# A change to a kernel

A Trainium2 kernel in raw Bass. Each change is traced through the code before it is run; then its result is given, and at the end why.

## The inputs

From the reference program:

~~~python
D_MODEL = 1024
BATCH = 1
SEQ = 512
DEPTH = 2
DEC_BATCH = 8
DEC_SEQ = 4
PAST_LEN = 256
PAGE_SIZE = 128
N_A = DEPTH // 2
N_B = DEPTH - N_A
MEM_TOKENS = 256
MEM_HEADS = 4
MEM_HEAD_DIM = D_MODEL // 16
MEM_WIDTH = MEM_HEADS * MEM_HEAD_DIM
MIX_WIDTH = D_MODEL - MEM_WIDTH
POOL_WINDOWS = (2, 4, 8, 16)
POOL_GROUPS = len(POOL_WINDOWS)
GROUP_WIDTH = MIX_WIDTH // POOL_GROUPS
POOL_HIST = max(POOL_WINDOWS) - 1
DIFF_HEAD_DIM = 64
DIFF_HEADS = MIX_WIDTH // (2 * DIFF_HEAD_DIM)
DIFF_V_DIM = 2 * DIFF_HEAD_DIM
D_FF = 4 * D_MODEL
ROPE_THETA = 10000.0
Q_BLOCK = 128
RMS_EPS = 1e-6
NEG_INF = -1e30
kernel_name = "yoco_pool_diffattn_mem_decoder_step"
~~~

The reference program's inputs, by name, type and shape:

~~~text
x_prompt: float32 [1, 512, 1024]
x_sample: float32 [8, 4, 1024]
state_pool: float32 [1, 8, 15, 768]
cache_mem_k: float32 [2, 8, 256, 4, 64]
cache_mem_v: float32 [2, 8, 256, 4, 64]
cache_k: float32 [20, 128, 6, 2, 64]
cache_v: float32 [20, 128, 6, 128]
page_table: int32 [8, 2]
mem_prompt: float32 [1, 256, 1024]
norm1: float32 [2, 1024]
norm2: float32 [2, 1024]
final_norm: float32 [1024]
kv_norm: float32 [1024]
mem_norm: float32 [1024]
w_in: float32 [2, 1024, 1024]
w_out: float32 [2, 1024, 1024]
w_mem_k: float32 [2, 1024, 256]
w_mem_v: float32 [2, 1024, 256]
w_pool: float32 [1, 4, 192, 192]
pool_scale: float32 [1, 768]
w_k: float32 [1024, 768]
w_v: float32 [1024, 768]
lambda_q1: float32 [1, 64]
lambda_k1: float32 [1, 64]
lambda_q2: float32 [1, 64]
lambda_k2: float32 [1, 64]
subln: float32 [1, 128]
w_mlp1: float32 [2, 1024, 4096]
w_mlp2: float32 [2, 4096, 1024]
~~~

## The kernel

This version passes the check below. Parts that the changes do not touch are left out, as marked.

~~~python
import concourse.bass as bass
from concourse import mybir
from contextlib import ExitStack
import math
import numpy as np
D = 1024
P = 128
KT = D // P
PROMPT, REQS, STEPS = 512, 8, 4
SAMPLE = REQS * STEPS
TOK = PROMPT + SAMPLE
HALF = TOK // 2
# ... lines 13 to 34 left out
KQ = KT // 2
# ... lines 36 to 55 left out
G_MEM, G_IN0, G_MLP0, G_IN1, G_KV, G_MLP1, G_FINAL = range(7)
# ... lines 57 to 61 left out
GROUP = 40
# ... lines 63 to 79 left out
        for c in range(REQS // 2):
            heads.insert(DECODE_AT[c], ("decode", c, 0))
        items += heads
    return items
ITEMS = attention_items(0) + attention_items(1)
# ... lines 85 to 91 stand in the diff
    F32, F32R, I32 = mybir.dt.float32, mybir.dt.float32r, mybir.dt.int32
    ALU, ACT, AX = mybir.AluOpType, mybir.ActivationFunctionType, mybir.AxisListType
    ctx = ExitStack()
    with ctx:
        base = nc.sbuf_base
# ... lines 97 to 109 left out
        X = new("residual", [P, KT, TOK])
        a_at, b_at = take(8 * KT * TOK), take(8 * KT * TOK)
        A = place("operand_a", [P, 2, KT, TOK], F32R, a_at)
        B = place("operand_b", [P, 2, KT, TOK], F32R, b_at)
        z_at = take(4 * KT * TOK)
        Z = place("projected", [P, KT, TOK], F32, z_at)
# ... lines 116 to 122 left out
        rms = new("inv_rms", [P, TOK])
# ... lines 124 to 150 left out
        mixed_tokens = place("mixed_tokens", [P, 3, 2, KQ, HALF], F32R, kv_at)
        mixed_raw = place("mixed_tokens_raw", [P, 3, 2, KQ, HALF], F32, kv_at)
        up_a = place("up_weights_a", [P, 4, 2, D // 2], F32R, z_at)
        up_b_at = kv_at + 24 * KQ * HALF
# ... lines 155 to 172 left out
        def gain(g, k):
            return par[:, C_GAIN + g * KT + k:C_GAIN + g * KT + k + 1]
# ... lines 175 to 186 left out
        def sem(name):
            return ctx.enter_context(nc.semaphore(name))
# ... lines 189 to 215 left out
        decode_mixed, decode_copied = sem("decode_mixed"), sem("decode_copied")
        memdec_mixed, memdec_copied = sem("memdec_mixed"), sem("memdec_copied")
        sub_mean = sem("sub_mean")
        sub_root, sub_rms, sub_mm = sem("sub_root"), sem("sub_rms"), sem("sub_mm")
        sub_sample, sample_lo = sem("sub_sample"), sem("sample_lo")
# ... lines 221 to 227 stand in the diff
        tok_mixed, late_hi, late_lo = sem("tok_mixed"), sem("late_hi"), sem("late_lo")
        up_sum, up_hi, up_lo = sem("up_sum"), sem("up_hi"), sem("up_lo")
        up_done, up_copied, up_read = sem("up_done"), sem("up_copied"), sem("up_read")
        up_joined = sem("up_joined")
        even_done, even_out = sem("even_done"), sem("even_out")
# ... lines 233 to 237 left out
        class Order:
            def __init__(self, eng, s):
                self.eng, self.sem, self.n = eng, s, 0
            def step(self, ins):
                self.n += 1
                ins.then_inc(self.sem, 1)
            def settle(self):
                self.eng.wait_ge(self.sem, self.n)
            def chain(self, ins):
                self.step(ins)
                self.settle()
# ... lines 249 to 252 left out
        def half(hf):
            return slice(CUT, TOK) if hf else slice(0, CUT)
# ... lines 255 to 258 left out
        def half_rms(hf):
            return ps[:, 4 + hf, 0:half_cols(hf)]
# ... lines 261 to 276 left out
        def up_tokens(h2, q, r, kk):
            first, second = slice(0, HALF), slice(HALF, TOK)
            if q in (0, 1):
                return h2[:, r, kk, first if q == 0 else second]
            if q in (4, 5):
                return h2[:, r, KQ + kk, first if q == 4 else second]
            return mixed_tokens[:, {2: 0, 3: 1, 6: 2}[q], r, kk, :]
# ... lines 284 to 306 left out
        EARLY_DONE = FIRST_HEAD + ITEMS[FIRST_HEAD:].index(("diff", EARLY_HEADS - 1, QT - 1)) + 3
# ... lines 308 to 316 left out
        def _(sp):
            def load(u, first):
                s = u % RAW
                if not first:
                    sp.wait_ge(weight_lo, u - RAW + 1)
                n = unit_cols(u)
                sp.dma_start(raw[:, s, 0:n], weights[u][:, 0:n]).then_inc(raw_loaded[s], 16)
            def load_units(a, b):
# ... lines 325 to 328 left out
                if turns > 1:
                    with sp.Fori(0, turns) as t:
                        for s in range(RAW):
                            u = t * RAW + (a + s)
                            sp.wait_ge(weight_lo, u - RAW + 1)
                            sp.dma_start(raw[:, s, :], weights[u]).then_inc(raw_loaded[s], 16)
# ... lines 335 to 338 left out
            def load_mlp(u0):
                for n in range(PAIRS):
                    for c in range(2):
                        u, m = u0 + pair_unit(n) + c, 2 * n + c
                        sp.wait_ge(weight_lo, u - RAW + 1)
                        sp.dma_start(raw[:, u % RAW, :], weights[u0 + 2 * KT * (m // KT) + m % KT])\
# ... lines 345 to 349 left out
            def load_down(u0, d):
# ... lines 351 to 353 left out
                sp.wait_ge(weight_lo, u - RAW + 1)
                sp.dma_start(raw[:, u % RAW, :].rearrange("p (m c) -> p m c", m=2),
                             weights[m:m + 2, :, part].rearrange("m p c -> p m c")).then_inc(raw_loaded[u % RAW], 16)
            def load_chunks(n):
                at = DEC.index(n)
                if n == DEC[4]:
                    sp.wait_ge(k_roped, 1)
                    sp.wait_ge(q_roped, 1)
                c0 = chunk_of(n)
                for part, mem_part, pages_part, loaded, used in ((0, memK, cacheK, k_loaded, scored),
                                                                 (1, memV, cacheV, v_loaded, mixed)):
                    if at >= 1:
                        sp.wait_ge(used, DEC[at - 1] + 1)
                    for c in (c0, c0 + 1):
                        s = c % 2
                        kind, l, i = chunks[c]
                        if kind == "mem":
                            sp.dma_start(kv[:, s, part, 0:1024], mem_part[l, i]).then_inc(loaded[s], 16)
                        else:
                            for g in range(PAGES):
                                page = sp.value_load(pg[0:1, PAGES * i + g:PAGES * i + g + 1], min_val=0,
                                                     max_val=cacheK.shape[0] - 1)
                                sp.dma_start(kv[:, s, part, g * 768:(g + 1) * 768], pages_part[page])\
                                    .then_inc(loaded[s], 16)
            sp.dma_start(par[:, :], params).then_inc(par_loaded, 16)
            sp.dma_start(memX[:, 0:KT // 2, :], memT[:, 0:KT // 2, :]).then_inc(memx_loaded, 16)
            load_units(0, 1)
            sp.dma_start(memX[:, KT // 2:KT, :], memT[:, KT // 2:KT, :]).then_inc(memx_loaded_late, 16)
            load_units(1, 2)
            sp.dma_start(X[:, :, :], xT).then_inc(x_loaded, 16)
            load_units(2, 4)
            sp.dma_start(con[:, :], consts).then_inc(con_loaded, 16)
            sp.dma_start(pg[:, :], pages).then_inc(pg_loaded, 16)
            load_units(4, 12)
            sp.dma_start(histb[:, :, :, :], hist).then_inc(hist_loaded, 16)
            sp.wait_ge(norm_lo, KT)
            sp.wait_ge(sq_ready, KT)
# ... lines 391 to 395 left out
            sp.wait_ge(unit_done, U_MLP0 + pair_unit(PAIRS - 1) + 2)
# ... lines 397 to 400 left out
            sp.wait_ge(mixed, DEC[3] + 1)
            sp.dma_start(rope[:, :, :], ropes).then_inc(rope_loaded, 16)
            load_units(U_K + 3, U_OUT1 + HL)
            sp.wait_ge(pg_loaded, 16)
            for n in DEC[4:]:
                load_chunks(n)
# ... lines 407 to 413 stand in the diff
        def _(pe):
            def unit(u, j, act, kts=tuple(range(KT)), cols=TOK, ready=None, base_kt=0, first=False, mid=None, late=None):
                pe.wait_ge(weight_lo, u + 1)
                if not first:
                    pe.wait_ge(unit_out, u - PS + 1)
                n = cols // 2 if cols == TOK else cols
                for q, k in enumerate(kts):
                    if ready:
                        ready(k)
                    if mid and q == len(kts) // 2:
                        mid()
# ... lines 425 to 427 left out
                    for wr, ar in ((0, 0), (0, 1), (1, 0)):
                        for hf in range(cols // n):
# ... lines 430 to 433 left out
            def norm_sum(r, cols=TOK):
                pe.wait_ge(sq_summed, (KT - 1) * (r + 1))
                n = cols // 2 if cols == TOK else cols
                for hf in range(cols // n):
# ... lines 438 to 440 left out
            def final_norm(hf):
                pe.wait_ge(sq_summed, (KT - 1) * (R_FINAL + 1) - 1)
                pe.wait_ge(sq_ready, KT * (R_FINAL + 1) + hf)
                for c, t in enumerate(STAT_AT[hf]):
                    at = ps[:, 6 + hf, c:c + 1]
                    pe.matmul(at, sq_sum[:, t:t + P], ones[:, 0:1], start=True, stop=False)
                    mm = pe.matmul(at, SQ[:, (KT - 1) % 2, t:t + P], ones[:, 0:1], start=False, stop=True)
                mm.then_inc(norm_mm, 1)
            def final_spread(hf):
                pe.wait_ge(rms_ready, R_FINAL + hf + 1)
                for c, t in enumerate(STAT_AT[hf]):
                    new = c * P
                    skip = half(hf).start + new - t
                    mm = pe.matmul(ps[:, 4 + hf, new:new + P - skip], half_stats(hf)[:, c:c + 1].to_broadcast([P, P]),
                                   ident[:, skip:P], start=True, stop=True)
                mm.then_inc(rms_spread, 1)
            def normed(g):
                return lambda k: pe.wait_ge(norm_lo, KT * g + k + 1)
            def mlp(u0, h2, hidden, g, r, final=False):
                l = int(r == R_MLP1)
                def up_pair(n):
                    pair = pair_index(l, n)
                    for q in range(7):
# ... lines 464 to 481 left out
                        for kk in range(KQ):
                            if n == FIRST_DOWN and q == 2:
                                pe.wait_ge(tok_lo, KQ * l + kk + 1)
                            for wr, ar in ((0, 0), (0, 1), (1, 0)):
                                mm = pe.matmul(up_bank(UP_BANK[q]), up_split(q)[:, wr, lo_of(kk)],
                                               up_tokens(h2, q, ar, kk),
                                               start=(kk == 0 and wr == 0 and ar == 0),
                                               stop=(kk == KQ - 1 and wr == 1))
                        if q < SUMS:
# ... lines 491 to 499 stand in the diff
                        for wr, ar in ((0, 0), (0, 1), (1, 0)):
                            for bank, part in zip(at, cols):
                                mm = pe.matmul(ps[:, bank, 0:part.stop - part.start], w(wr),
                                               hidden[:, ar, 4 * (c % 2) + kk, part],
                                               start=(kk == 0 and wr == 0 and ar == 0),
                                               stop=(kk == KQ - 1 and wr == 1))
                    return mm
                tokens = (slice(0, HALF), slice(HALF, TOK))
                def down(d):
                    pe.wait_ge(weight_lo, u0 + down_unit(d) + 1)
                    if d:
                        pe.wait_ge(even_out, DOWNS * l + d)
                    else:
                        pe.wait_ge(unit_out, u0 + PLAIN)
                    down_rows(d, 0, tokens, (0, 1)).then_inc(even_done, 1)
# ... lines 515 to 525 stand in the diff
                    pe.wait_ge(weight_lo, u0 + j + 1)
                    pe.wait_ge(unit_out, u0 + j - PS + 1)
                    for k in PLAIN_ORDER:
                        if j == 0:
                            pe.wait_ge(norm_lo, KT * g + k + 1)
                        if j == 0 and k < KQ:
                            pe.wait_ge(late_lo, KQ * l + k + 1)
                        for wr, ar in ((0, 0), (0, 1), (1, 0)):
                            for hf in range(2):
                                act = hidden[:, ar, KQ + k, 0:HALF] if hf and k < KQ else h2[:, ar, k, tokens[hf]]
# ... lines 536 to 551 left out
            def scores(n):
# ... lines 553 to 561 left out
                if kind == "mem":
                    for hh in range(2):
                        lane = slice(64 * hh, 64 * hh + 64)
                        mm = pe.matmul(sc[:, hh, 0:MEM], Z[lane, 6 + a, i * P:(i + 1) * P], memKT[lane, l, a, :],
# ... lines 566 to 575 left out
                elif kind == "diff":
                    for j in range(2):
                        lane = slice(64 * j, 64 * j + 64)
                        pe.matmul(sc[:, j, 0:(i + 1) * P], Z[lane, a, i * P:(i + 1) * P],
# ... lines 580 to 672 left out
            def memdec_turn(n):
                pe.wait_ge(memdec_copied, MEMDEC.index(n) + 1)
# ... lines 675 to 678 left out
            def decode_turn(n):
                pe.wait_ge(decode_copied, DECODE.index(n) + 1)
# ... lines 681 to 713 left out
            def cat_ready(k):
                if k >= 6:
                    pe.wait_ge(cat_lo, 1)
                else:
                    pe.wait_ge(unit_out, U_POOL + POOL_OUT.index(k) + 1)
# ... lines 719 to 733 left out
            for j in range(KT):
                mid = (lambda: scores(0) if j == 2 else memory_step(0, 2 * (j - 3))) if j >= 2 else None
# ... lines 736 to 752 left out
            for j, o in enumerate(POOL_OUT):
                pair = o // 3
                kts = [3 * pair + k for k in ((0, 1), (0, 1, 2), (1, 2))[o % 3]]
                pe.wait_ge(mix_lo, max(POOL_TILES.index(k) for k in kts) + 1)
# ... lines 757 to 760 left out
            for j in range(KT):
                mid = (lambda: scores(L0_ITEMS) if j == 2 else memory_step(L0_ITEMS, 2 * (j - 3))) if j >= 2 else None
# ... lines 763 to 770 left out
            for j in range(MIXT):
                unit(U_K + j, j, B, ready=normed(G_KV) if j == 0 else None,
                     mid=(lambda: mix(FIRST_HEAD - 1)) if j == 0 else None)
# ... lines 774 to 835 left out
        def _(act):
            own = Order(act, act_order)
            def weight_high(u, s, turn_value, first=False):
# ... lines 839 to 842 left out
                act.activation(split[:, s % HL, 0, 0:n], raw[:, s, 0:n], ACT.Copy).then_inc(weight_hi, 1)
# ... lines 844 to 846 left out
            def norm_high(g, k, src, dst):
                act.activation(dst, src, ACT.Copy, scale=gain(g, k)).then_inc(norm_hi, 1)
            def square(r, k, src, cols):
                if k >= 2 or r:
                    act.wait_ge(sq_summed, (KT - 1) * r + (max(k - 2, 1) if k >= 2 else 0))
                act.activation(SQ[:, k % 2, 0:cols], src, ACT.Square).then_inc(sq_ready, 1)
# ... lines 853 to 863 left out
            def residual_tokens(u, k, r, dst, raw_tokens):
                act.wait_ge(unit_out, u + 1)
                act.wait_ge(tok_raw, KT * (r == R_MLP1) + k + 1)
                if k < KQ:
                    act.activation(dst[:, 0, k, 0:HALF], T[:, k, 0:HALF], ACT.Copy)
                    act.activation(dst[:, 0, k, HALF:TOK], raw_tokens[:, k, HALF:TOK], ACT.Copy).then_inc(norm_hi, 1)
                else:
                    act.activation(dst[:, 0, k, :], raw_tokens[:, k, :], ACT.Copy).then_inc(norm_hi, 1)
                square(r, k, X[:, k, :], TOK)
            def late_tokens(u0, hidden):
                act.wait_ge(unit_done, u0)
                for k in range(KQ):
                    act.activation(hidden[:, 0, KQ + k, 0:HALF], T[:, k, HALF:TOK], ACT.Copy).then_inc(late_hi, 1)
            def up_high(u0, i, n, q):
# ... lines 878 to 887 left out
                if q < SUMS:
                    if l or n > FIRST_DOWN:
                        act.wait_ge(up_done, pair * SUMS + (q + 1 - SUMS))
                    act.activation(up_split(q)[:, 0, :], up_source(q, s), ACT.Copy).then_inc(up_hi, 1)
                else:
                    if n > FIRST_DOWN:
                        act.wait_ge(unit_done, i * 16 + (u0 + pair_unit(n - 1) + 2))
                    act.activation(up_split(q)[:, 0, :], up_source(q, s), ACT.Copy).then_inc(weight_hi, 2)
            def mlp(u0, hidden, r, nr, gs):
                l = int(u0 == U_MLP1)
                def down_high(i, d):
# ... lines 899 to 901 left out
                    act.activation(split[:, d % HL, 0, :], raw[:, u % RAW, :], ACT.Copy).then_inc(weight_hi, 1)
# ... lines 903 to 917 left out
                def step(i, n):
                    more = n < PAIRS - 1
                    down_high(i, 2 * n - 4)
                    act.wait_ge(up_done, i * (4 * SUMS) + (pair_index(l, n) * SUMS + 1))
                    act.activation(up_part[:, 0, :], up_bank(BANK_A), ACT.Copy).then_inc(up_copied, 1)
                    down_high(i, 2 * n - 3)
                    for q in range(SUMS if more else 0):
                        if q == SUMS - 1:
                            hidden_high(i, n, 0)
                            hidden_high(i, n, 1)
                        up_high(u0, i, n + 1, q)
                    if more:
                        up_high(u0, i, n + 1, 6)
                    else:
                        hidden_high(i, n, 0)
                        hidden_high(i, n, 1)
                if l == 0:
                    act.wait_ge(pool_stored, 16)
                for k in range(KQ):
                    act.wait_ge(tok_mixed, KQ * l + k + 1)
                    act.activation(mixed_tokens[:, :, 0, k, :], mixed_raw[:, :, 1, k, :], ACT.Copy).then_inc(tok_hi, 1)
# ... lines 939 to 976 left out
            def items_copy(n):
# ... lines 978 to 982 left out
                cols = {"mem": 512, "memdec": 256, "diff": (i + 1) * P, "decode": 4 * GROUP}[kind]
# ... lines 984 to 986 left out
                act.activation(PT[n % 2][:, 0:cols], ps[:, t0, 0:cols], ACT.Copy).then_inc(copied, 1)
# ... lines 988 to 998 left out
            def head_high(h):
                act.wait_ge(sub_turned, h + 1)
                act.activation(A[:, 0, h, 0:PROMPT], ps[:, TURN_BANK[h], :], ACT.Copy, scale=gsub).then_inc(mix_hi, 1)
            def attention(n0, n1):
                items_exp(n0)
                for n in range(n0, n1 + 3):
# ... lines 1005 to 1012 left out
                    if n - 2 in DECODE:
                        act.wait_ge(decode_mixed, DECODE.index(n - 2) + 1)
                        act.activation(decode_rows(n - 2), ps[:, 7, 0:3 * P], ACT.Copy).then_inc(decode_copied, 1)
# ... lines 1016 to 1044 left out
            def memory_step(n0, at):
                items_copy(n0 + at)
                if n0 + at - 1 in MEMDEC:
                    n = n0 + at - 1
                    act.wait_ge(memdec_mixed, MEMDEC.index(n) + 1)
                    act.activation(memdec_rows(n), ps[:, 7, 0:MEM], ACT.Copy).then_inc(memdec_copied, 1)
                if at + 2 < L0_ITEMS:
                    items_exp(n0 + at + 2)
            def pool_line(q):
# ... lines 1054 to 1061 left out
                act.activation(ln[:, 16:16 + PROMPT], Z[:, o, 0:PROMPT], ACT.Copy).then_inc(line_ready, 1)
                act.activation(reqs[:, :, 0:HIST], histb[:, o, :, :], ACT.Copy).then_inc(line_ready, 1)
# ... lines 1064 to 1066 left out
            def pool_high(q):
                act.wait_ge(pooled, q + 1)
                act.activation(A[:, 0, POOL_TILES[q], :], T[:, 2 + q % 2, :], ACT.Copy).then_inc(mix_hi, 1)
            for j in range(KT):
# ... lines 1071 to 1077 left out
                if j == 1:
                    act.wait_ge(memv_turned, 1)
                    for l in range(2):
                        act.activation(memVt[:, l, :, :], ps[:, 6 + l, :].rearrange("p (k f) -> p k f", k=2), ACT.Copy)\
# ... lines 1082 to 1090 left out
            def mixed_high(j):
                o = POOL_OUT[j]
                act.wait_ge(unit_done, U_POOL + j + 1)
                act.activation(halves(B[:, 0, o, :]), unit_psum(j), ACT.Copy,
# ... lines 1095 to 1103 left out
            act.activation(B[:, 0, 6:8, :], Z[:, 6:8, :], ACT.Copy).then_inc(cat_hi, 1)
# ... lines 1105 to 1115 left out
            for j in range(KT):
# ... lines 1117 to 1125 left out
                norm_high(G_KV, j, X[:, j, :], B[:, 0, j, :])
# ... lines 1127 to 1130 left out
            for j in range(MIXT + 1):
                if j < MIXT - HL:
                    high(U_V + j + HL)
                if j == 0:
                    act.wait_ge(drained, FIRST_HEAD)
                    act.activation(A[:, 0, 6:8, :], Z[:, 6:8, :], ACT.Copy).then_inc(cat_hi, 1)
                if j >= 1:
                    h = j - 1
                    act.wait_ge(v_turned, h + 1)
                    own.step(act.activation(Vt[:, :, h * P:(h + 1) * P],
                                            ps[:, 4 + 2 * (h % 2), :].rearrange("p (t e) -> p t e", t=QT), ACT.Copy))
                    act.activation(Vn[:, h * P:(h + 1) * P], ps[0:SAMPLE, 5 + 2 * (h % 2), 0:P], ACT.Copy)\
# ... lines 1143 to 1146 left out
            own.step(act.activation(SQ[:, 0, 0:NS], small[0], ACT.Square))
            act.activation(SQ[:, 1, 0:NS].rearrange("p (h t) -> p h t", h=MIXT), Z[:, 0:MIXT, PROMPT:TOK], ACT.Square,
# ... lines 1149 to 1157 left out
            act.activation(A[:, 0, 0:MIXT, PROMPT:TOK], Z[:, 0:MIXT, PROMPT:TOK], ACT.Copy, scale=gsub)\
               .then_inc(mix_hi, 1)
            for j in range(KT):
                if j == KQ:
                    act.wait_ge(k_stored, 16)
                if j == KT - 1:
                    late_tokens(U_MLP1, A)
                    high(U_OUT1 + j + HL)
                residual_tokens(U_OUT1 + j, j, R_MLP1, B, B_raw)
                if j < KT - 1:
# ... lines 1168 to 1179 stand in the diff
            def weight_rest(u, s, first=False):
                dve.wait_ge(weight_hi, u + 1)
                n = unit_cols(u)
                dve.tensor_tensor(split[:, s % HL, 1, 0:n], raw[:, s, 0:n], split[:, s % HL, 0, 0:n].bitcast(F32),
                                  ALU.subtract).then_inc(weight_lo, 1)
# ... lines 1185 to 1187 left out
            def norm_rest(g, k, src, dst):
                dve.wait_ge(norm_hi, KT * g + k + 1)
                dve.scalar_tensor_tensor(out=dst[1], in0=src, scalar=gain(g, k), in1=dst[0].bitcast(F32),
                                         op0=ALU.mult, op1=ALU.subtract).then_inc(norm_lo, 1)
            def pair_of(op, k, cols=TOK):
                return op[:, 0, k, 0:cols], op[:, 1, k, 0:cols]
            def inverse(r):
                dve.wait_ge(root_ready, r + 1)
                t = rms_mem[:, :] if r == R_MEM else rms[:, :]
# ... lines 1197 to 1199 left out
            def add_residual(u, j, o):
                dve.wait_ge(unit_done, u + 1)
                dve.tensor_tensor(halves(X[:, o, :]), unit_psum(j), halves(X[:, o, :]), ALU.add).then_inc(unit_out, 1)
            def out_units(u0, g, dst, raw_tokens, l, hidden):
                for k in range(KT):
                    if k == KT - 1:
                        for kk in range(KQ):
                            dve.wait_ge(late_hi, KQ * l + kk + 1)
                            dve.tensor_tensor(hidden[:, 1, KQ + kk, 0:HALF], T[:, kk, HALF:TOK],
                                              hidden[:, 0, KQ + kk, 0:HALF].bitcast(F32), ALU.subtract)\
# ... lines 1210 to 1212 left out
                    at = T[:, k, :] if k < KQ else raw_tokens[:, k, :]
                    ins = dve.scalar_tensor_tensor(out=at, in0=X[:, k, :], scalar=gain(g, k), in1=rms[:, :],
                                                   op0=ALU.mult, op1=ALU.mult)
                    if k < KQ:
# ... lines 1217 to 1223 left out
                    kk = k - KQ
                    if k >= KQ:
                        if l and k == KQ:
                            dve.wait_ge(k_stored, 16)
                        dve.wait_ge(tok_raw, KT * l + k + 1)
                        t2, t3, t4 = (mixed_raw[:, c, 1, kk, :] for c in range(3))
                        own.chain(dve.tensor_tensor(t3, at[:, HALF:TOK], T[:, kk, HALF:TOK], ALU.subtract))
                        own.chain(dve.tensor_tensor(t2, t3, T[:, kk, 0:HALF], ALU.add))
                        dve.tensor_tensor(t4, at[:, 0:HALF], t2, ALU.subtract).then_inc(tok_mixed, 1)
                        dve.wait_ge(tok_mixed, KQ * l + kk + 1)
                    dve.wait_ge(norm_hi, KT * g + k + 1)
                    if k < KQ:
                        dve.tensor_tensor(dst[:, 1, k, 0:HALF], at[:, 0:HALF], dst[:, 0, k, 0:HALF].bitcast(F32),
                                          ALU.subtract)
                    lanes = slice(HALF if k < KQ else 0, TOK)
# ... lines 1239 to 1241 left out
            def up_rest(u0, i, n, q):
# ... lines 1243 to 1249 left out
                ins = dve.tensor_tensor(at[:, 1, :], up_source(q, u % RAW), at[:, 0, :].bitcast(F32), ALU.subtract)
# ... lines 1251 to 1254 left out
            def mlp(u0, r, g, dst):
# ... lines 1256 to 1261 left out
                def add_even(i, d):
                    k = 2 * (d % 4)
                    dve.wait_ge(even_done, i * 8 + (DOWNS * l + d + 1))
                    dve.tensor_tensor(halves(X[:, k, :]), ps[:, 0:2, 0:HALF], halves(X[:, k, :]), ALU.add)\
                        .then_inc(even_out, 1)
                def add_odd(i, d):
                    k = 2 * (d % 4) + 1
                    dve.wait_ge(unit_done, i * 16 + (u0 + down_unit(d) + 1))
                    dve.tensor_tensor(halves(X[:, k, :]), ps[:, 2:4, 0:HALF], halves(X[:, k, :]), ALU.add)\
                        .then_inc(unit_out, 1)
                def tokens_rest(kk):
                    dve.wait_ge(tok_hi, KQ * l + kk + 1)
                    dve.tensor_tensor(mixed_tokens[:, :, 1, kk, :], mixed_raw[:, :, 1, kk, :],
                                      mixed_tokens[:, :, 0, kk, :].bitcast(F32), ALU.subtract).then_inc(tok_lo, 1)
                def plain(j):
# ... lines 1277 to 1282 left out
                    dve.scalar_tensor_tensor(out=halves(T[:, j % 2, :]), in0=unit_psum(j), scalar=0.0,
                                             in1=halves(rms[:, :]), op0=ALU.max, op1=ALU.mult).then_inc(unit_out, 1)
# ... lines 1285 to 1290 left out
                def step(i, n):
                    more = n < PAIRS - 1
                    pair = pair_index(l, n)
                    s1, s16, s165 = (up_part[:, c, :] for c in range(3))
                    t1, t2 = T[:, 0, :], T[:, 1, :]
                    d0 = 2 * n - 4
                    def ahead(*qs):
                        for q in qs if more else ():
                            up_rest(u0, i, n + 1, q)
                    down_rest(i, d0)
                    dve.wait_ge(up_copied, i * 4 + (pair + 1))
                    dve.wait_ge(up_done, i * (4 * SUMS) + (pair * SUMS + 3))
                    dve.tensor_tensor(s16, up_bank(BANK_B), s1, ALU.add).then_inc(up_joined, 1)
                    dve.wait_ge(up_joined, i * 12 + (pair * 3 + 1))
                    dve.tensor_tensor(s165, up_bank(BANK_C), s16, ALU.add).then_inc(up_read, 1)
                    down_rest(i, d0 + 1)
                    dve.wait_ge(hid_lo, i * 8 + (DOWNS * l + 2 * n))
                    dve.wait_ge(up_read, i * 12 + (pair * 3 + 1))
                    dve.wait_ge(up_done, i * (4 * SUMS) + (pair * SUMS + 4))
                    dve.tensor_tensor(s16, up_bank(BANK_D), s16, ALU.add)
                    dve.tensor_tensor(t2[:, HALF:TOK], up_bank(BANK_D), s165, ALU.add).then_inc(up_read, 1)
                    ahead(0)
                    dve.wait_ge(up_done, i * (4 * SUMS) + (pair * SUMS + 5))
                    dve.tensor_tensor(t1[:, 0:HALF], up_bank(BANK_A), s1, ALU.add).then_inc(up_read, 1)
                    ahead(1)
                    dve.wait_ge(up_done, i * (4 * SUMS) + (pair * SUMS + 6))
                    dve.tensor_tensor(t1[:, HALF:TOK], up_bank(BANK_C), s165, ALU.add).then_inc(up_joined, 1)
                    dve.wait_ge(up_joined, i * 12 + (pair * 3 + 2))
                    dve.scalar_tensor_tensor(out=t1, in0=t1, scalar=0.0, in1=rms[:, :], op0=ALU.max,
                                             op1=ALU.mult).then_inc(unit_out, 1)
                    dve.wait_ge(unit_done, i * 16 + (u0 + pair_unit(n) + 2))
                    dve.tensor_tensor(t2[:, 0:HALF], up_bank(BANK_D), s16, ALU.add).then_inc(up_joined, 1)
                    dve.wait_ge(up_joined, i * 12 + (pair * 3 + 3))
                    dve.scalar_tensor_tensor(out=t2, in0=t2, scalar=0.0, in1=rms[:, :], op0=ALU.max,
                                             op1=ALU.mult).then_inc(unit_out, 1)
                    ahead(2, 3)
                    dve.wait_ge(unit_out, i * 16 + (u0 + pair_unit(n) + 2))
                    add_even(i, d0)
                    ahead(4)
                    add_odd(i, d0)
                    ahead(5)
                    add_even(i, d0 + 1)
                    ahead(6)
                    add_odd(i, d0 + 1)
# ... lines 1335 to 1359 left out
            def items_weight(n):
# ... lines 1361 to 1372 left out
                elif kind == "diff":
# ... lines 1374 to 1376 left out
                    ins = dve.scalar_tensor_tensor(out=pr[:, 0, 0:k], in0=pr[:, 1, 0:k], scalar=ratio[:, s:s + 1],
# ... lines 1378 to 1382 left out
            def items_bias(n):
# ... lines 1384 to 1395 left out
                if kind == "diff":
                    ins = dve.scalar_tensor_tensor(out=nb[:, s, :], in0=mx[:, s, :], scalar=-SCALE, in1=exp_shift,
# ... lines 1398 to 1431 left out
            def head_factors(k0, k1, roots):
                dve.wait_ge(sub_root, roots)
                own.chain(dve.reciprocal(rr2[:, k0:k1], rr[:, k0:k1]))
                dve.tensor_tensor(rr2[:, k0:k1], rr2[:, k0:k1], keep[:, k0:k1], ALU.mult).then_inc(sub_rms, 1)
# ... lines 1436 to 1567 left out
            for j in range(2, MIXT):
                rest(U_POOL + j + HL)
                mixed_rest(j)
                if j == 3:
                    dve.wait_ge(cat_hi, 1)
                    dve.tensor_tensor(B[:, 1, 6:8, :], Z[:, 6:8, :], B[:, 0, 6:8, :].bitcast(F32), ALU.subtract)\
# ... lines 1574 to 1579 left out
            for j in range(KT):
# ... lines 1581 to 1583 left out
                dve.tensor_tensor(halves(Z[:, IN_ORDER[1][j], :]), unit_psum(j), halves(rms[:, :]), ALU.mult)\
# ... lines 1585 to 1588 left out
                norm_rest(G_KV, j, X[:, j, :], pair_of(B, j))
# ... lines 1590 to 1592 left out
            for j in range(MIXT):
                dve.wait_ge(unit_done, U_K + j + 1)
                dve.tensor_tensor(halves(Kt[:, j, :]), unit_psum(j), halves(rms[:, :]), ALU.mult).then_inc(unit_out, 1)
                rest(U_K + j + HL)
            for j in range(MIXT):
# ... lines 1598 to 1600 left out
                dve.tensor_tensor(halves(T[:, j % TS, :]), unit_psum(j), halves(rms[:, :]), ALU.mult)\
# ... lines 1602 to 1606 left out
                for h in ([j] if j < 4 else [4, 5] if j == 4 else []):
                    own.step(dve.tensor_tensor(swap[:, h, :], swap[:, h, :], rope[:, 1, :], ALU.mult))
                    own.chain(dve.tensor_tensor(Kt[:, h, :], Kt[:, h, :], rope[:, 0, :], ALU.mult))
                    ins = dve.tensor_tensor(Kt[:, h, :], Kt[:, h, :], swap[:, h, :], ALU.add)
                if j == 4:
                    ins.then_inc(k_roped, 1)
                if j == 1:
                    dve.wait_ge(cat_hi, 2)
                    dve.tensor_tensor(A[:, 1, 6:8, :], Z[:, 6:8, :], A[:, 0, 6:8, :].bitcast(F32), ALU.subtract)\
                       .then_inc(cat_lo, 1)
            attention(FIRST_HEAD, len(ITEMS))
            zs = Z[:, 0:MIXT, PROMPT:TOK]
# ... lines 1619 to 1650 left out
            last = KT - 1
            def add_half(hf):
                dve.wait_ge(half_done, hf + 1)
                dve.tensor_tensor(X[:, last, half(hf)], ps[:, 2 * (last % PS) + hf, 0:half_cols(hf)], X[:, last, half(hf)],
                                  ALU.add).then_inc(half_added, 1)
            def inverse_half(hf):
                dve.wait_ge(root_ready, R_FINAL + hf + 1)
                dve.reciprocal(half_stats(hf), half_stats(hf)).then_inc(rms_ready, 1)
            def scale_rows(hf, k0, k1):
                dve.wait_ge(rms_spread, hf + 1)
                dve.wait_ge(half_added, hf + 1)
                for k in range(k0, k1):
                    dve.scalar_tensor_tensor(out=Z[:, k, half(hf)], in0=X[:, k, half(hf)], scalar=gain(G_FINAL, k),
# ... lines 1664 to 1675 stand in the diff
            def sum_squares(r, cols=TOK):
                if r:
                    pool.wait_ge(norm_mm, r)
                for k in range(1, KT - (r == R_FINAL)):
                    pool.wait_ge(sq_ready, KT * r + k + 1)
                    if k >= 2:
                        pool.wait_ge(sq_summed, (KT - 1) * r + k - 1)
                    a = SQ[:, 0, 0:cols] if k == 1 else sq_sum[:, 0:cols]
                    pool.tensor_tensor(sq_sum[:, 0:cols], a, SQ[:, k % 2, 0:cols], ALU.add).then_inc(sq_summed, 1)
            def up_weights(u0, i, n, which):
# ... lines 1686 to 1692 left out
                for c in which:
                    if c == 0:
# ... lines 1695 to 1697 left out
                        ins = pool.tensor_tensor(s1, a21, a22, ALU.add)
                    elif c == 1:
# ... lines 1700 to 1703 left out
                        ins = pool.tensor_tensor(s2, s1, a11, ALU.subtract)
                    elif c == 2:
                        pool.wait_ge(up_sum, pair * 4 + 2)
                        ins = pool.tensor_tensor(a21, a11, a21, ALU.subtract)
                    else:
                        pool.wait_ge(up_sum, pair * 4 + 3)
                        pool.wait_ge(up_lo, pair * SUMS + 3)
                        ins = pool.tensor_tensor(s2, a12, s2, ALU.subtract)
                    ins.then_inc(up_sum, 1)
            def mlp(u0, hidden, r):
# ... lines 1714 to 1719 left out
                def step(i, n):
                    if n < PAIRS - 1:
                        up_weights(u0, i, n + 1, (0, 1, 2))
                    for c in range(2):
                        hidden_rest(i, n, c)
                    if n < PAIRS - 1:
                        up_weights(u0, i, n + 1, (3,))
# ... lines 1727 to 1729 left out
                with pool.Fori(0, LOOPS) as i:
                    for n in range(2, 6):
                        step(i, n)
                step(0, PAIRS - 2)
                step(0, PAIRS - 1)
# ... lines 1735 to 1739 left out
            def query_blocks(layer):
                for hh in range(2):
                    lane = slice(64 * hh, 64 * hh + 64)
                    for pr in range(MEM_PAIRS):
                        c = 8 * pr + 4 * hh
                        ins = pool.tensor_copy(QbdM[lane, :, pr, c:c + STEPS],
                                               Z[lane, 6 + pr, PROMPT:TOK].rearrange("p (b t) -> p b t", b=REQS))
# ... lines 1747 to 1750 left out
            own.step(pool.memset(epsc, EPS))
            own.step(pool.memset(eps_sub, EPS * SUB))
            own.step(pool.memset(exp_shift[:, 0:1], -SHIFT))
            own.step(pool.memset(exp_shift[:, 1:2], 0.0))
            own.step(pool.memset(line[:, :, 0:16], 0.0))
            own.step(pool.memset(QbdM[:, :, :, :], 0.0))
# ... lines 1757 to 1762 left out
            own.settle()
# ... lines 1764 to 1766 left out
            for q, o in enumerate(POOL_TILES):
# ... lines 1768 to 1773 left out
                for p0, p1, w in parts:
                    src, shift, n = ln, 1, 0
                    while shift < w:
# ... lines 1777 to 1779 left out
                        if n:
                            own.settle()
                        own.step(pool.tensor_tensor(dst[p0:p1, t0:EXT], src[p0:p1, t0:EXT],
                                                    src[p0:p1, t0 - shift:EXT - shift], ALU.add))
                        src, shift, n = dst, 2 * shift, n + 1
                    own.settle()
# ... lines 1786 to 1788 left out
            pool.dma_start(o_pool, Z[:, 0:MIXT, PROMPT - HIST:PROMPT]).then_inc(pool_stored, 16)
# ... lines 1790 to 1799 left out
            rotate(q_swapped, Z)
            pool.wait_ge(q_swapped, 64)
            pool.wait_ge(rope_loaded, 16)
            for h in range(HEADS):
                own.step(pool.tensor_tensor(swap[:, h, :], swap[:, h, :], rope[:, 1, :], ALU.mult))
                own.chain(pool.tensor_tensor(Z[:, h, :], Z[:, h, :], rope[:, 0, :], ALU.mult))
                ins = pool.tensor_tensor(Z[:, h, :], Z[:, h, :], swap[:, h, :], ALU.add)
                if h < HEADS - 1:
                    own.step(ins)
# ... lines 1809 to 1814 left out
            for h in range(HEADS):
                for j in range(2):
                    lane = slice(64 * j, 64 * j + 64)
                    c = 8 * h + 4 * j
                    ins = pool.tensor_copy(Qbd[lane, h, :, c:c + STEPS],
                                           Z[lane, h, PROMPT:TOK].rearrange("p (b t) -> p b t", b=REQS))
# ... lines 1821 to 1829 left out
            for n, (kind, a, i) in enumerate(ITEMS):
                if kind == "diff":
                    k = QT * a + i
                    pool.wait_ge(drained, n + 1)
                    if k >= 2:
                        pool.wait_ge(squared, k - 1)
                    pool.tensor_scalar(SQ[:, 0, k % 2 * P:k % 2 * P + P], O[:, k, :], CLAMP, -CLAMP, ALU.min, ALU.max)\
# ... lines 1837 to 1842 stand in the diff
    return nc
def _units(w):
    k, m = w.shape
    return w.reshape(k // P, P, m // P, P).transpose(2, 1, 0, 3).reshape(m // P, P, k)
def _lanes(v):
    return v.T.reshape(-1, P, v.shape[0]).transpose(1, 0, 2)
# ... lines 1849 to 1874 left out
def kernel(x_prompt, x_sample, state_pool, cache_mem_k, cache_mem_v, cache_k, cache_v, page_table, mem_prompt,
           norm1, norm2, final_norm, kv_norm, mem_norm, w_in, w_out, w_mem_k, w_mem_v, w_pool, pool_scale,
# ... lines 1877 to 1898 left out
    params = np.concatenate(
        [tile(v) for v in (a["mem_norm"], a["norm1"][0], a["norm2"][0], a["norm1"][1], a["kv_norm"],
                           a["norm2"][1], a["final_norm"], a["pool_scale"][0], a["subln"][0])]
# ... lines 1902 to 1906 left out
    ins = {
        "x": _lanes(tokens), "mem": _lanes(a["mem_prompt"][0]),
        "hist": a["state_pool"][0].transpose(2, 0, 1).reshape(MIXT, P, REQS, HIST).transpose(1, 0, 2, 3),
        "params": params, "consts": _constants(), "angles": _angles(), "weights": weights,
        "mem_k": mem_k, "mem_v": mem_v,
        "page_k": a["cache_k"].transpose(0, 3, 4, 2, 1).reshape(n_pool, P, 768),
# ... lines 1913 to 1936 left out
~~~

## The check

Each version is built for the chip and then run in the instruction-level simulator with its race detector on. The run must end, and the outputs must be finite and agree with the reference within bounds. A version can fail by a data race, a semaphore race, a deadlock, NaN or inf, wrong values, a read of memory that it has not written, or a refusal by the build. The simulator fills memory that was never written with NaN and refuses most reads of bytes that still belong to an earlier tile. The race detector takes semaphore waits and drains, with what follows from them, as order. Queue order serves between TensorE's matmuls and transposes, except in the row-tile case below; on another engine it does not order a compute instruction's write after an earlier compute instruction's read, whatever the distance. It also counts as data races, when nothing orders them, two engines on one PSUM bank and 32-partition quadrant, reads included; two matmuls from different row tiles of one tiling mode into one bank and quadrant; and two Pool instructions in which different Q7 cores both read or both write the same 16 partitions, the cores being counted from each operand's start partition. A wait on an engine's compute instruction covers its earlier compute instructions. Most reads of SBUF or PSUM bytes last written under another tensor's name are refused, padding included.

## Change 1, to the kernel above

~~~diff
--- before.py
+++ after.py
@@ -85,7 +85,8 @@
 L0_ITEMS = len(attention_items(0))
 EARLY_HEADS = 4
 EARLY = QT * EARLY_HEADS
-Y_STORES = [(0, 0, 4), (0, 4, 8), (1, 0, 3), (1, 3, 6), (1, 6, 8)]
+OWN = 5
+Y_STORES = [(0, 0, OWN), (0, OWN, KT), (1, 0, 3), (1, OWN, KT), (1, 3, OWN)]
 FIRST_HEAD = 2 * L0_ITEMS
 def build(nc, xT, memT, hist, params, consts, ropes, weights, memK, memV, cacheK, cacheV, pages,
           o_y, o_pool, o_memk, o_memv, o_k, o_v, o_pools, o_vs):
@@ -221,7 +222,7 @@
         sub_scaled, sub_turned = sem("sub_scaled"), sem("sub_turned")
         const_ready, mask_ready = sem("const_ready"), sem("mask_ready")
         lam_dot, lam_exp = sem("lam_dot"), sem("lam_exp")
-        y_ready = sem("y_ready")
+        y_ready, y_pool, rms_copied = sem("y_ready"), sem("y_pool"), sem("rms_copied")
         half_done, half_added, rms_spread = sem("half_done"), sem("half_added"), sem("rms_spread")
         stored = sem("stored")
         tok_raw, tok_hi, tok_lo = sem("tok_raw"), sem("tok_hi"), sem("tok_lo")
@@ -407,7 +408,10 @@
             load_units(U_OUT1 + HL, U_MLP1)
             load_mlp(U_MLP1)
             for hf, k0, k1 in Y_STORES:
-                sp.wait_ge(y_ready, KT * hf + k1)
+                if k0 < OWN:
+                    sp.wait_ge(y_ready, OWN * hf + k1)
+                else:
+                    sp.wait_ge(y_pool, hf + 1)
                 sp.dma_start(o_y[:, k0:k1, half(hf)], Z[:, k0:k1, half(hf)]).then_inc(stored, 16)
             sp.wait_ge(stored, 16 * len(Y_STORES))
         @block.tensor
@@ -491,9 +495,11 @@
                             mm.then_inc(up_done, 1)
                         else:
                             mm.then_inc(unit_done, 2)
-                def down_rows(d, h, cols, at):
+                def down_rows(d, h, cols, at, mid=None):
                     c = d // 4
                     for kk in range(KQ):
+                        if mid and kk == KQ - 1:
+                            mid()
                         if d % 4 == 0 and h == 0:
                             pe.wait_ge(hid_lo, DOWNS * l + 4 * c + kk + 1)
                         w = lambda wr: split[:, d % HL, wr, h * D // 2 + kk * P:h * D // 2 + (kk + 1) * P]
@@ -515,11 +521,11 @@
                     if d:
                         pe.wait_ge(unit_out, u0 + down_unit(d - 1) + 1)
                     if final and d == DOWNS - 1:
-                        for hf in range(2):
-                            down_rows(d, 1, (half(hf),), (2 + hf,)).then_inc(half_done, 1)
-                        for hf in range(2):
-                            final_norm(hf)
-                            final_spread(hf)
+                        down_rows(d, 1, (half(0),), (2,)).then_inc(half_done, 1)
+                        down_rows(d, 1, (half(1),), (3,), mid=lambda: final_norm(0)).then_inc(half_done, 1)
+                        final_spread(0)
+                        final_norm(1)
+                        final_spread(1)
                     else:
                         down_rows(d, 1, tokens, (2, 3)).then_inc(unit_done, 1)
                 def up_plain(j):
@@ -1168,12 +1174,22 @@
                     high(U_OUT1 + j + HL)
             mlp(U_MLP1, A, R_MLP1, R_FINAL, [])
             act.wait_ge(sq_summed, (KT - 1) * R_FINAL + KT - 3)
-            for hf in range(2):
+            def square_half(hf):
                 act.wait_ge(half_added, hf + 1)
                 act.activation(SQ[:, (KT - 1) % 2, half(hf)], X[:, KT - 1, half(hf)], ACT.Square).then_inc(sq_ready, 1)
+            def root_half(hf):
                 act.wait_ge(norm_mm, R_FINAL + hf + 1)
                 act.activation(half_stats(hf), ps[:, 6 + hf, 0:len(STAT_AT[hf])], ACT.Sqrt, bias=epsc, scale=1.0 / D)\
                    .then_inc(root_ready, 1)
+            def rms_half(hf):
+                act.wait_ge(rms_spread, hf + 1)
+                act.activation(rms[:, half(hf)], half_rms(hf), ACT.Copy).then_inc(rms_copied, 1)
+            square_half(0)
+            root_half(0)
+            square_half(1)
+            rms_half(0)
+            root_half(1)
+            rms_half(1)
         @block.vector
         def _(dve):
             own = Order(dve, dve_order)
@@ -1664,12 +1680,11 @@
                                              in1=half_rms(hf), op0=ALU.mult, op1=ALU.mult).then_inc(y_ready, 1)
             add_half(0)
             inverse_half(0)
-            scale_rows(0, 0, 2)
             add_half(1)
-            scale_rows(0, 2, 5)
+            scale_rows(0, 0, 4)
             inverse_half(1)
-            scale_rows(0, 5, KT)
-            scale_rows(1, 0, KT)
+            scale_rows(0, 4, OWN)
+            scale_rows(1, 0, OWN)
         @block.gpsimd
         def _(pool):
             own = Order(pool, pool_order)
@@ -1837,6 +1852,14 @@
                         .then_inc(clamped, 1)
             sum_squares(R_MLP1)
             mlp(U_MLP1, A, R_FINAL)
+            for hf in range(2):
+                pool.wait_ge(rms_copied, hf + 1)
+                pool.wait_ge(half_added, hf + 1)
+                for k in range(OWN, KT):
+                    ins = pool.scalar_tensor_tensor(out=Z[:, k, half(hf)], in0=X[:, k, half(hf)],
+                                                    scalar=gain(G_FINAL, k), in1=rms[:, half(hf)], op0=ALU.mult,
+                                                    op1=ALU.mult)
+                ins.then_inc(y_pool, 1)
             for s, n in ((memk_stored, 16), (memv_stored, 16), (pool_stored, 16), (pools_stored, 16),
                          (v_stored, 32), (k_stored, 16)):
                 pool.wait_ge(s, n)
~~~

### Trace

1. The hunks, in order.
 - `Y_STORES` and `OWN = 5`: five stores, rows 0..4 or 5..7 of each half.
 - Semaphores `y_pool` and `rms_copied` are added.
 - SP: stores with `k0 < OWN` wait `y_ready` at `OWN * hf + k1`; the others wait `y_pool` at `hf + 1`.
 - PE `down_rows`: a `mid` callback before `kk == KQ - 1`.
 - PE tail: half 0 rows into bank 2; half 1 rows into bank 3 with `final_norm(0)` (bank 6) inside; then spread 0 (bank 4), norm 1 (bank 7), spread 1 (bank 5).
 - ACT tail: square, root and a new copy `rms_half` from `half_rms(hf)` into `rms`.
 - DVE tail: rows 0..4 only, in a new order.
 - Pool tail: rows 5..7 by `scalar_tensor_tensor` from `X` and `rms` into `Z`.

2. Do the store waits count right? DVE increments `y_ready` once per row: `scale_rows(0, 0, 4)` reaches 4, `scale_rows(0, 4, OWN)` 5, `scale_rows(1, 0, OWN)` 10. The waits are 5 for (0,0,5), 8 for (1,0,3), 10 for (1,3,5). Half 1 rows 0..2 bring 6, 7, 8. Pool increments `y_pool` after row 7 of each half, giving 1 and 2 against waits of 1 and 2. Its rows 5 and 6 are earlier instructions on the same engine, which a wait on the last one covers. `stored` ends at 16 × 5 = 80. The counts agree.

3. Can the callback inside the half 1 group deadlock? With KQ = 4 it runs before kk = 3. `final_norm(0)` waits `sq_summed` 7·(R_FINAL+1) − 1, which is the six sums k = 1..6 of Pool's `sum_squares`, and `sq_ready` 8·(R_FINAL+1), which is seven whole squares plus `square_half(0)`. That square waits `half_added` 1, from `add_half(0)`, which waits `half_done` 1, attached to the half 0 rows already issued. PE then proceeds to kk = 3 and `half_done` 2. No cycle there.

4. Does the callback harm the open sum in bank 3? Its matmuls use `ps[:, 6 + hf, c:c + 1]`, bank 6, the first of each pair with `start=True`. The Trainium skill's PSUM page says a first matmul clears the written bits only in the bank that holds its output, so bank 3's bits stay and kk = 3 adds.

5. Does the rest of the chain end? ACT: `root_half(0)` waits `norm_mm` R_FINAL+1, from the callback. DVE: `inverse_half(0)` waits that root, then `add_half(1)` waits `half_done` 2, which PE gives after kk = 3. `square_half(1)` waits `half_added` 2. PE's `final_spread(0)` waits `rms_ready` R_FINAL+1, already given. `rms_half(0)` waits `rms_spread` 1. `final_norm(1)` waits the second square; `root_half(1)` waits it; `inverse_half(1)` follows `scale_rows(0, 0, 4)`, which needs `rms_spread` 1 and `half_added` 1. `final_spread(1)` and `rms_half(1)` close it. Pool waits `rms_copied` 1 and 2. Everything terminates.

6. Does `square_half(1)` overwrite `SQ` slot 1 under `final_norm(0)`? It follows `root_half(0)` on ACT, whose wait on `norm_mm` R_FINAL+1 covers those reads. It also waited `sq_summed` 7·R_FINAL + 5, the sum that read slot 1 at k = 5. Ordered.

7. Who else reads `rms` when ACT overwrites it? DVE read it in the MLP steps. `rms_spread` 1 follows `rms_ready` from `inverse_half(0)`, a DVE instruction later than those reads, so the wait covers them. Pool reads `rms[:, half(hf)]` after `rms_copied`, written under the name `rms`. Pool's `X` rows 5 and 6 were added by DVE before `add_half(0)`, and row 7 by `add_half(hf)` itself, both covered by `half_added`. `Z` shares bytes with `up_a`; PE's last reads of `up_a` precede the spread on PE, and Pool writes `Z` as `Z`. All Pool operands are SBUF, so its lack of a PSUM path is respected.

8. Do different engines meet in one bank? `half_rms(hf)` is `ps[:, 4 + hf, 0:half_cols(hf)]`. DVE's `scale_rows` reads it as `in1=half_rms(hf)`, after `dve.wait_ge(rms_spread, hf + 1)` and `half_added`. ACT's new line `act.activation(rms[:, half(hf)], half_rms(hf), ACT.Copy)` reads the same bank after `act.wait_ge(rms_spread, hf + 1)`. Both span all 128 partitions.

9. Is there an order between those reads for half 0? After `add_half(1)`, DVE goes to `scale_rows(0, 0, 4)`: four reads of bank 4 once `rms_spread` is 1. ACT runs `square_half(1)` after `half_added` 2 and then `rms_half(0)` once `rms_spread` is 1. DVE waits neither on `rms_copied` nor on any ACT increment made after the copy before those four rows. ACT waits on no `y_ready`. The next DVE wait on ACT is `inverse_half(1)`, on `root_ready` R_FINAL+2; that root follows `rms_half(0)`, so it orders the copy only before `scale_rows(0, 4, OWN)`. Rows 0..3 stay unordered with it.

10. Half 1: after `final_spread(1)`, ACT's `rms_half(1)` and DVE's `scale_rows(1, 0, OWN)` both wait `rms_spread` 2 and read bank 5. Nothing printed after that links them.

11. Does read against read matter? The Trainium skill's PSUM page states that a ScalarE read with a VectorE read of one bank and quadrant raises the collision error, and the check counts reads. In time they also meet: ACT has one half-width square before its copy, DVE four scaling rows after the same `add_half(1)`.

12. Other banks: `add_half(0)` reads half 0's bank while PE works in bank 3; `root_half(0)` reads bank 6 while PE works in 3. Those are disjoint. Whether `scalar_tensor_tensor` is accepted on Pool is not stated; nothing printed forbids it.

13. Weighing: counts, liveness and SBUF order hold. The one fault is structural: ACT's copy and DVE's scaling share bank 4, then bank 5, released by the same `rms_spread` value and never ordered with each other. The forecast is a data race, a PSUM bank conflict met first on bank 4.

Verdict before the run: it fails with a data race (chance of passing: 5 in 100).

### Result

The version was refused by the build.

~~~text
ValueError: I-15905: Engine Pool is invalid for TensorScalarPtr instruction. Must be DVE. A scalar_tensor_tensor runs only on the Vector engine (DVE), and the compiler refuses the program. Use nc.vector.scalar_tensor_tensor
  line 1946, in kernel: build(nc, *args)
  line 1688, in build: @block.gpsimd
  line 1859, in _: ins = pool.scalar_tensor_tensor(out=Z[:, k, half(hf)], in0=X[:, k, half(hf)],
~~~

## Trying a fix

The message refuses a `TensorScalarPtr` on Pool: the added `ins = pool.scalar_tensor_tensor(...)`, met while building `@block.gpsimd`, takes the pointer scalar `gain(G_FINAL, k)`, and a `scalar_tensor_tensor` must run on DVE. Step 12 left this open. Rows 5 to 7 can stay on Pool with two plain `tensor_tensor` products, a settled order between them, and the [P, 1] gain spread by `to_broadcast`, as `final_spread` does with its statistic. A Pool `tensor_scalar` with that pointer could meet the same rule. No other printed Pool line uses this form. The build stopped before the fault of steps 9 and 10 could show: `rms_half(hf)` and `scale_rows` read bank `4 + hf` unordered. DVE must wait `rms_copied` at `hf + 1`; that orders every scaling row after the copy.

~~~diff
--- before.py
+++ after.py
@@ -1675,4 +1675,5 @@
             def scale_rows(hf, k0, k1):
                 dve.wait_ge(rms_spread, hf + 1)
+                dve.wait_ge(rms_copied, hf + 1)
                 dve.wait_ge(half_added, hf + 1)
                 for k in range(k0, k1):
@@ -1857,7 +1858,7 @@
                 pool.wait_ge(half_added, hf + 1)
                 for k in range(OWN, KT):
-                    ins = pool.scalar_tensor_tensor(out=Z[:, k, half(hf)], in0=X[:, k, half(hf)],
-                                                    scalar=gain(G_FINAL, k), in1=rms[:, half(hf)], op0=ALU.mult,
-                                                    op1=ALU.mult)
+                    own.chain(pool.tensor_tensor(Z[:, k, half(hf)], X[:, k, half(hf)], rms[:, half(hf)], ALU.mult))
+                    ins = pool.tensor_tensor(Z[:, k, half(hf)], Z[:, k, half(hf)],
+                                             gain(G_FINAL, k).to_broadcast([P, half_cols(hf)]), ALU.mult)
                 ins.then_inc(y_pool, 1)
             for s, n in ((memk_stored, 16), (memv_stored, 16), (pool_stored, 16), (pools_stored, 16),
~~~

Pool already runs `tensor_tensor`, in place on `Z` too, and `own.chain` orders the two products. The new DVE wait closes no cycle: ACT's first copy needs `half_added` 2, given before scaling, and its second needs `inverse_half(1)`, which precedes `scale_rows(1, 0, OWN)`. The order of multiplication changes only rounding. Remaining risks are the broadcast operand on Pool and left-out lines: `half_stats` may share bytes with `rms`. These are moderate against an otherwise closed chain. Chance of passing: 82 in 100.

The patched version passed the check.

The run confirms that two `tensor_tensor` products with a broadcast gain build on Pool and that the whole patched version passes in the simulator; it was not run on a chip. The patch cures the refusal. No run tested the new DVE wait alone, so its need rests on the code. It gives up the overlap of ACT's copy with DVE's scaling, and Pool settles once per row. The forecast's remark on `half_stats` guesses at left-out lines.

## Why change 1 failed

The deciding rule comes from the message alone: `scalar_tensor_tensor` belongs to the Vector engine, wherever its operands lie, and a refused instruction means that the simulator never starts. Before the change these products ran in `scale_rows` on `dve`, which takes the instruction.

The two-engine read of banks 4 and 5 is a separate fault, and no run showed it. Its rule is that a ScalarE read and a VectorE read of one PSUM bank and 32-partition quadrant need an order between them. A shared release by `rms_spread` gives none. Before the change ACT did not read `half_rms(hf)` in this tail, so only DVE read those banks after the spread.

The trace in hindsight. Step 12 says of `scalar_tensor_tensor` on Pool that acceptance "is not stated; nothing printed forbids it". That is no false statement, but it leaves the question open, and the verdict then skipped the build, which precedes any race. Step 7 had passed the operands as legal by memory only, not by instruction and engine. Step 13 calls the shared PSUM banks "The one fault": the refused instruction is another and is met first, so the forecast of a data race missed the way the version failed.

The printed code gave a hint, not proof: every earlier `scalar_tensor_tensor` shown is on `dve`, while the Pool lines use `tensor_tensor`, `tensor_scalar`, `tensor_copy` and `memset`. The added line was the first such use printed on Pool and deserved the top rank as a risk.

Steps 8 to 10, and the rule in step 11, hold by the code as a second fault, though no run reached it. That the two reads also meet in time, as step 11 says, was not measured. Step 5 says that `rms_ready` is "already given" at `final_spread(0)`. PE may have to wait there, but the increment needs nothing later from PE, so the chain still ends. The patched version orders those reads by `rms_copied` and passed a check that counts them. The counts in step 2 hold.

To carry over. When a change moves work to another engine, check first that this engine accepts that very instruction, before counting semaphores or banks.
